# A change to a kernel

A Trainium2 kernel in raw Bass. Each change is traced through the code before it is run; then its result is given, and at the end why.

## The inputs

From the reference program:

~~~python
D_MODEL = 1024
BATCH = 1
SEQ = 128
DEPTH = 2
DEC_BATCH = 1
DEC_SEQ = 1024
PAST_LEN = 128
GRID_W = 64
MIXER_ORDER = ('rglru', 'pool')
N_MIXERS = len(MIXER_ORDER)
D_RNN = D_MODEL
N_LRU_BLOCKS = 4
LRU_BLOCK = D_RNN // N_LRU_BLOCKS
CONV_W = 4
CONV_LEFT = 2
LRU_C = 8.0
POOL_WINDOWS = (2, 4, 8, 16)
N_POOL_GROUPS = len(POOL_WINDOWS)
POOL_GROUP = D_MODEL // N_POOL_GROUPS
D_FF = -(-8 * D_MODEL // (3 * 256)) * 256
N_MOD = 6
EPS = 1e-6
POS_THETA = 10000.0
kernel_name = 'hybrid_rglru_pool_diffusion_step'
_drawn_inputs = setup_inputs
def setup_inputs(seed: int = 0) -> dict:
    key = jax.random.key(seed)
    ks = iter(jax.random.split(key, 48))
    d = D_MODEL
    def nrm(shape, scale):
        return jax.random.normal(next(ks), shape, jnp.float32) * scale
    def gain(shape):
        return 1.0 + nrm(shape, 0.05)
    def lru_lambda():
        u = jax.random.uniform(next(ks), (2, D_RNN), jnp.float32, 0.9, 0.999)
        a0 = u ** (1.0 / LRU_C)
        return jnp.log(a0) - jnp.log1p(-a0)
    inp = {}
    inp['x_prompt'] = nrm((BATCH, SEQ, d), 1.0)
    inp['x_sample'] = nrm((DEC_BATCH, DEC_SEQ, d), 1.0)
    inp['state_l0_rglru'] = nrm((DEC_BATCH, 2, D_RNN), 0.5)
    inp['c'] = nrm((DEC_BATCH, d), 1.0)
    inp['c_ctx'] = nrm((d,), 1.0)
    inp['l0_mod_w'] = nrm((d, N_MOD * d), 0.5 * d ** -0.5)
    inp['l0_mod_b'] = nrm((N_MOD * d,), 0.01)
    inp['l0_mix_pre_g'] = gain((d,))
    inp['l0_mix_post_g'] = gain((d,))
    inp['l0_w_in'] = nrm((d, 2 * D_RNN), d ** -0.5)
    inp['l0_conv_w'] = nrm((CONV_W, D_RNN), CONV_W ** -0.5)
    inp['l0_conv_b'] = nrm((D_RNN,), 0.01)
    inp['l0_gate_a_w'] = nrm((2, N_LRU_BLOCKS, LRU_BLOCK, LRU_BLOCK), LRU_BLOCK ** -0.5)
    inp['l0_gate_a_b'] = nrm((2, D_RNN), 0.01)
    inp['l0_gate_x_w'] = nrm((2, N_LRU_BLOCKS, LRU_BLOCK, LRU_BLOCK), LRU_BLOCK ** -0.5)
    inp['l0_gate_x_b'] = nrm((2, D_RNN), 0.01)
    inp['l0_lambda'] = lru_lambda()
    inp['l0_w_out'] = nrm((D_RNN, d), D_RNN ** -0.5)
    inp['l0_ffn_pre_g'] = gain((d,))
    inp['l0_ffn_post_g'] = gain((d,))
    inp['l0_ffn_w_in'] = nrm((d, 2 * D_FF), d ** -0.5)
    inp['l0_ffn_w_out'] = nrm((D_FF, d), D_FF ** -0.5)
    inp['l1_mod_w'] = nrm((d, N_MOD * d), 0.5 * d ** -0.5)
    inp['l1_mod_b'] = nrm((N_MOD * d,), 0.01)
    inp['l1_mix_pre_g'] = gain((d,))
    inp['l1_mix_post_g'] = gain((d,))
    inp['l1_pool_w'] = nrm((N_POOL_GROUPS, POOL_GROUP, POOL_GROUP), POOL_GROUP ** -0.5)
    inp['l1_pool_b'] = nrm((d,), 0.01)
    inp['l1_pool_scale'] = gain((d,))
    inp['l1_ffn_pre_g'] = gain((d,))
    inp['l1_ffn_post_g'] = gain((d,))
    inp['l1_ffn_w_in'] = nrm((d, 2 * D_FF), d ** -0.5)
    inp['l1_ffn_w_out'] = nrm((D_FF, d), D_FF ** -0.5)
    return inp
def setup_inputs(seed=0):
    import zlib
    import numpy as np
    out = dict(_drawn_inputs(seed))
    spreads = {}
    factors = {'state_l0_rglru': 8.0,
     'l0_mix_post_g': 4.17,
     'l0_gate_a_b': 36.849,
     'l0_gate_x_b': 8.0,
     'l0_ffn_pre_g': 3.031,
     'l0_ffn_post_g': 3.997,
     'l1_mod_b': 4.097,
     'l1_mix_pre_g': 4.377,
     'l1_mix_post_g': 4.257,
     'l1_pool_b': 35.158,
     'l1_pool_scale': 3.825,
     'l1_ffn_pre_g': 3.297,
     'l1_ffn_post_g': 4.248}
    for name, (base, spread) in spreads.items():
        noise = np.random.default_rng([zlib.crc32(name.encode()), seed]).standard_normal(out[name].shape)
        drawn = base * np.exp(spread * noise) if base else spread * noise
        out[name] = __import__('jax').numpy.asarray(drawn.astype(out[name].dtype))
    for name, factor in factors.items():
        out[name] = (out[name] * factor).astype(out[name].dtype)
    return out
~~~

## The kernel

This version passes the check below. Parts that the changes do not touch are left out, as marked.

~~~python
from contextlib import ExitStack
import numpy as np
import concourse.bass as bass
from concourse import mybir
F32 = mybir.dt.float32
F32R = mybir.dt.float32r
ALU = mybir.AluOpType
ACT = mybir.ActivationFunctionType
P = 128
D = 1024
KT = D // P
CTX = 128
LAT = 1024
T = CTX + LAT
NG = 3
GT = T // NG
DFF = 2816
HB = 2
NB = DFF // (HB * P)
# ... lines 20 to 70 left out
def landed_values():
    count, out = [0, 0], []
# ... lines 73 to 83 left out
O_XIN = 0
O_WOUT = O_XIN + 2 * T // P
O_FFN = [O_WOUT + 24, 0]
O_POOL = O_FFN[0] + 24 * NB
O_FFN[1] = O_POOL + 24
O_LAST = [start + 24 * (NB - 1) for start in O_FFN]
PAIRS = [0, 6 * NB]
# ... lines 91 to 100 left out
def program(nc, a, scratch_x, scratch_h, consts, outs):
    ctx = ExitStack()
    at = [(nc.sbuf_base + 31) // 32 * 32]
    def place(name, shape, dt, offset):
        return nc.alloc_sbuf_tensor_at(name, shape, dt, offset=offset)
# ... lines 106 to 116 left out
    mv_hi = place("mv_hi", [P, KT, T], F32R, r_hi)
    mv_lo = place("mv_lo", [P, KT, T], F32R, r_lo)
    x_old = place("x_old", [P, KT, T], F32, r_hi)
    wide = place("wide", [P, KT, T], F32, r_lo)
# ... lines 121 to 128 left out
    r_z = region(7 * T * 4)
    lru_a = place("lru_a", [P, 2, T], F32, r_z)
    lru_i = place("lru_i", [P, 2, T], F32, r_z + 2 * T * 4)
    lru_m = place("lru_m", [P, 2, T], F32, r_z + 4 * T * 4)
    lru_f = place("lru_f", [P, T], F32, r_z + 6 * T * 4)
    h_sum = place("h_sum", [P, 6, T], F32, r_z)
    hid_hi = place("hid_hi", [P, HB, T], F32R, r_z)
# ... lines 136 to 141 stand in the diff
    pool_d = place("pool_d", [P, 3, PL], F32, r_z)
    pool_g = place("pool_g", [P, 3, PL], F32, r_z + 3 * PL * 4)
    pos = place("pos", [P, NPOS], F32, r_z + 4 * D * 4)
    states_t = place("states_t", [16, P], F32, r_z + 6 * T * 4)
    acc = place("acc", [P, GT], F32, r_z + 7 * T * 4 - 2 * GT * 4)
    diag = place("diag", [P, GT], F32, r_z + 7 * T * 4 - GT * 4)
# ... lines 148 to 151 left out
    modv = place("modv", [P, 2, 48, 2], F32, region(2 * 96 * 4))
    coef = place("coef", [P, 2, 4, KT, 2], F32, region(2 * 4 * KT * 2 * 4))
# ... lines 154 to 159 left out
    with ctx:
        bank = [ctx.enter_context(nc.psum_tensor(f"bank{i}", [P, 512], F32)) for i in range(8)]
        NORM_BANK, MOD_BANK, T_BANKS = 6, 7, (4, 5, 7)
# ... lines 163 to 183 left out
        out_ready = sem("out_ready")
        out_taken = sem("out_taken")
        squares = sem("squares")
# ... lines 187 to 191 left out
        rstd_used = sem("rstd_used")
        t_ready, t_freed = sem("t_ready"), sem("t_freed")
        rstd_ready = sem("rstd_ready")
        x_new = sem("x_new")
        affine_ready = sem("affine_ready")
        mv_hi_done = sem("mv_hi_done")
        mv_ready = sem("mv_ready")
        x_stored = [sem(f"x_stored{g}") for g in range(NG)]
        x_loaded = [sem(f"x_loaded{g}") for g in range(NG)]
# ... lines 201 to 208 left out
        mixed_ready = sem("mixed_ready")
        gate_ready = sem("gate_ready")
        pair_ready = sem("pair_ready")
# ... lines 212 to 225 left out
        def group(t, g):
            return t[:, :, g * GT:(g + 1) * GT]
        def segments(g):
            return [(0, CTX, CTX_C), (CTX, GT, LAT_C)] if g == 0 else [(g * GT, (g + 1) * GT, LAT_C)]
        def released(w):
# ... lines 231 to 237 left out
            if item[0] == "pool":
                return out_ready, O_POOL + 24
            if item[0] in ("gate", "up"):
                return pair_ready, PAIRS[item[1]] + 6 * (item[2] + 1)
            return out_ready, O_FFN[item[1]] + 24 * (item[2] + 1)
        def slot(w):
            return w % 3
        def done_count(m):
# ... lines 246 to 251 stand in the diff
        @block.sync
        def _(sp):
# ... lines 254 to 335 left out
        def _(pe):
# ... lines 337 to 348 left out
            def as_split(n):
                def wait(part):
                    return lambda: pe.wait_ge(mv_ready, 4 * n + part + 1)
                return {2 * part: [wait(part)] for part in range(4)}
# ... lines 353 to 381 left out
            def norm_sum():
                n = sums[0]
                pe.wait_ge(acc_ready, n + 1)
                if n:
                    pe.wait_ge(rstd_used, n)
                for c in range(GT // P):
                    last = pe.matmul(bank[NORM_BANK][:, c:c + 1], acc[:, c * P:(c + 1) * P], ones[:, 0:1],
                                     start=True, stop=True)
                last.then_inc(sum_ready, 1)
                sums[0] += 1
            spreads = [0]
            def norm_spread():
                n = spreads[0]
                pe.wait_ge(diag_ready, n + 1)
                pe.matmul(bank[NORM_BANK][:, P:P + GT], ones[:, :], diag[:, :], start=True, stop=True
                          ).then_inc(spread_ready, 1)
                spreads[0] += 1
            def norm_both():
                norm_sum()
                norm_spread()
            def out_bank(n, i=None, per=0):
                free = bank_free(n)
                if free > 0:
                    pe.wait_ge(out_taken, free if i is None else i * per + free)
                return bank[out_bank_of(n)]
            def turn_x(t):
                pe.wait_ge(x_landed[t], 16)
                for half in range(2):
# ... lines 410 to 413 left out
                    last.then_inc(out_ready, 1)
# ... lines 415 to 437 left out
            pe.wait_ge(out_taken, O_WOUT)
            folds = {("branch", 2, 1): 8, ("branch", 2, 2): 9,
                     ("branch", 3, 0): 10, ("branch", 3, 1): 11, ("branch", 3, 2): 12}
            for item in MIX_PHASES:
# ... lines 442 to 459 left out
                for g in range(NG):
                    if (kind, n, g) in folds:
                        mod_fold(folds[kind, n, g])
                    for j in range(2):
                        if p >= 4:
                            pe.wait_ge(p_freed, p - 3)
                        product(bank[p % 4][:, 0:GT], columns(slot(w), j), moving_of(mv_hi, mv_lo, g), range(KT),
                                as_split(g) if item == ("rec", 0) and j == 0 else {}).then_inc(p_ready, 1)
                        p += 1
                if item == ("branch", 3):
                    pe.wait_ge(states_ready, 1)
                    pe.transpose(bank[NORM_BANK][0:16, 0:P], states[:, :], ident).then_inc(states_turned, 1)
# ... lines 472 to 480 stand in the diff
                        w = WEIGHT["w_out", m // 2]
                        pe.wait_ge(w_ready, w + 1)
                        product(out_bank(n)[:, 0:GT], columns(slot(w), m % 2), moving_of(mv_hi, mv_lo, g), range(KT),
                                as_split(NG + g) if (c, m) == (0, 0) else norms_at.get((c, g, m), {})
                                ).then_inc(out_ready, 1)
                        n += 1
                        done = n - O_WOUT
                        if done % 2 == 0 and 13 + done // 2 - 1 < 20:
                            mod_fold(13 + done // 2 - 1)
            def ffn_in(layer, b, g, j, i=None, gate_norms={}, up_norms={}):
                k = PAIRS[layer] + 6 * b + 2 * g + j
                wg, wu = WEIGHT["gate", layer, b], WEIGHT["up", layer, b]
                def at_round(v, per):
                    return v if i is None else i * per + v
                if g == 0 and j == 0:
                    pe.wait_ge(w_ready, at_round(wg + 1, 6))
                if k >= 2:
                    pe.wait_ge(silu_done, at_round(k - 1, 12))
                product(bank[2 * (k % 2)][:, 0:GT], columns(slot(wg), j), moving_of(mv_hi, mv_lo, g), range(KT),
                        gate_norms).then_inc(gate_ready, 1)
                if g == 0 and j == 0:
                    pe.wait_ge(w_ready, at_round(wu + 1, 6))
                if k >= 2:
                    pe.wait_ge(hid_ready, at_round(k - 1, 12))
                product(bank[2 * (k % 2) + 1][:, 0:GT], columns(slot(wu), j), moving_of(mv_hi, mv_lo, g), range(KT),
                        up_norms).then_inc(pair_ready, 1)
            def ffn_out(layer, b, g, m, i=None):
                n = O_FFN[layer] + 24 * b + KT * g + m
                wd = WEIGHT["down", layer, b]
                def at_round(v, per):
                    return v if i is None else i * per + v
                if m == 0:
                    if g == 0:
                        pe.wait_ge(w_ready, at_round(wd + 1, 6))
                    pe.wait_ge(hid_split, at_round(PAIRS[layer] + 6 * b + 2 * g + 2, 12))
                product(out_bank(n, i, 48)[:, 0:GT], columns(slot(wd), m, kt=HB), moving_of(hid_hi, hid_lo, g),
                        range(HB)).then_inc(out_ready, 1)
            def ffn_block(layer, b, i=None):
                m0, count = block_mods(layer, b)
                for g in range(NG):
                    for j in range(HB):
                        ffn_in(layer, b, g, j, i)
                        nth = 2 * g + j - 3
                        if 0 <= nth < count:
                            mod_fold(m0 + nth, i)
# ... lines 526 to 539 stand in the diff
                    for m in range(KT):
                        ffn_out(layer, 0, g, m)
                    if layer == 0 and g < 2:
                        mod_fold(20 + g)
            def ffn_rest(layer):
                with pe.Fori(0, LOOPS) as i:
# ... lines 546 to 574 stand in the diff
            pe.wait_ge(pool_ready_d, len(POOL_D))
            pe.wait_ge(pool_ready_g, len(POOL_G))
            def pool_out(g, m):
                gi, j = m // 2, m % 2
                product(out_bank(O_POOL + KT * g + m)[:, 0:GT],
                        lambda k: [t[:, slot(w), (gi * 2 + k) * 2 * P + j * P:(gi * 2 + k) * 2 * P + (j + 1) * P]
# ... lines 581 to 592 stand in the diff
                    ffn_in(1, NB - 1, g, j)
            pe.wait_ge(hid_split, PAIRS[1] + 6 * NB)
            def turn_y(g):
                pe.wait_ge(x_new, KT * (3 * NG + g + 1))
# ... lines 597 to 617 left out
        def _(act):
# ... lines 619 to 638 left out
            def split_hi(w, i=None):
# ... lines 640 to 643 left out
                if w >= 3:
                    s, v = released(w - 3)
                    act.wait_ge(s, v if i is None else i * (12 if s is pair_ready else 48) + v)
                elif w == 0:
# ... lines 648 to 657 stand in the diff
                act.activation(var[:, :], var[:, :], ACT.Sqrt).then_inc(rstd_ready, 1)
                stats[0] += 1
            affines = [0]
            def norm_hi(g):
                for part in range(4):
                    affines[0] += 1
                    act.wait_ge(affine_ready, affines[0])
# ... lines 665 to 681 stand in the diff
            act.wait_ge(out_ready, O_WOUT)
            for g in range(NG):
                norm_hi(g)
            def evacuate(item):
# ... lines 686 to 695 left out
                for g in range(NG):
# ... lines 697 to 699 left out
                    for j in range(2):
# ... lines 701 to 709 left out
                        else:
                            c0 = LP + g * GT - CTX
                            act.activation(rec[:, j, c0:c0 + GT], src[:, 0:GT], ACT.Copy).then_inc(p_freed, 1)
# ... lines 713 to 717 left out
            def gates(n):
                p = P_START["gates", n]
                for j in range(2):
                    for d in range(2):
# ... lines 722 to 727 left out
                        for dst, bias in ((lru_a, V_BA), (lru_i, V_BX)):
                            for g in range(NG):
                                act.wait_ge(p_ready, p + 1)
                                act.activation(dst[:, d, g * GT:(g + 1) * GT], bank[p % 4][:, 0:GT], ACT.Sigmoid,
                                               bias=vec[:, bias + col:bias + col + 1]).then_inc(p_freed, 1)
# ... lines 733 to 753 left out
            for g in range(NG):
                for t0, t1 in ((0, 2), (2, 8)):
                    act.wait_ge(mixed_ready, t1)
                    s0 = MIXED_AT[t0]
                    act.activation(group(mv_hi, g)[:, t0:t1], group(mixed, g)[:, s0:s0 + t1 - t0], ACT.Copy
                                   ).then_inc(mv_hi_done, 1)
# ... lines 760 to 762 left out
            def ffn_evacuate(layer, b, g, i=None, js=range(HB)):
                def at_round(v, per):
                    return v if i is None else i * per + v
                for j in js:
                    k = PAIRS[layer] + 6 * b + 2 * g + j
                    act.wait_ge(gate_ready, at_round(k + 1, 12))
                    if k >= 2:
                        act.wait_ge(hid_split, at_round(k - 1, 12))
                    act.activation(hid[:, k % 2, :], bank[2 * (k % 2)][:, 0:GT], ACT.Silu).then_inc(silu_done, 1)
                    act.wait_ge(hid_ready, at_round(k + 1, 12))
                    if b:
                        act.wait_ge(out_ready, at_round(O_FFN[layer] + 24 * (b - 1) + KT * (g + 1), 48))
                    act.activation(hid_hi[:, j, g * GT:(g + 1) * GT], hid[:, k % 2, :], ACT.Copy
                                   ).then_inc(hid_hi_done, 1)
            def ffn_block(layer, b, i=None, last=False):
                w = WEIGHT["gate", layer, b]
                split_hi(w + 2, i)
                for g in range(NG):
                    ffn_evacuate(layer, b, g, i)
# ... lines 782 to 800 stand in the diff
            def ffn_rest(layer):
                with act.Fori(0, LOOPS) as i:
                    ffn_block(layer, 1, i)
# ... lines 804 to 814 stand in the diff
                    if i:
                        act.wait_ge(begun, i)
                    k = tiles[i]
                    scale = 1.0 / WINDOWS[k // 2]
                    act.activation(buf[:, 0, PAD:PAD + CTX], wide[:, k, 0:CTX], ACT.Copy, scale=scale)
                    act.activation(buf[:, 0, 2 * PAD + CTX:2 * PAD + T], wide[:, k, CTX:T], ACT.Copy, scale=scale
# ... lines 821 to 823 left out
            act.wait_ge(affine_ready, affines[0])
# ... lines 825 to 828 left out
            for _, eng, i in sorted([(8 * i, "d", i) for i in range(len(POOL_D))] +
                                    [(12 * i, "g", i) for i in range(len(POOL_G))]):
                tiles, done, hi, of = ((POOL_D, pooled_d, pool_hi_d, of_d) if eng == "d" else
                                       (POOL_G, pooled_g, pool_hi_g, of_g))
# ... lines 833 to 840 stand in the diff
                    if t >= 4:
                        act.wait_ge(y_stored[t % 4], 16 * (t // 4))
                    for half in range(2):
                        n = 2 * t + half
                        act.wait_ge(t_ready, n + 1)
# ... lines 846 to 852 stand in the diff
            take_turned(NG - 1)
        @block.vector
        def _(dve):
# ... lines 856 to 902 left out
            def norm_stats(g):
                n = stats[0]
                dve.wait_ge(sum_ready, n + 1)
                link(dve.tensor_scalar(var[:, :], bank[NORM_BANK][:, 0:GT // P], 1.0 / D, EPS, ALU.mult, ALU.add))
                dve.reciprocal(var[:, :], var[:, :]).then_inc(var_ready, 1)
                dve.wait_ge(rstd_ready, n + 1)
                if n:
                    dve.wait_ge(spread_ready, n)
                dve.tensor_tensor(diag[:, :].rearrange("p (c t) -> p c t", t=P),
                                  ident.unsqueeze(1).to_broadcast([P, GT // P, P]),
                                  var[:, :].unsqueeze(2).to_broadcast([P, GT // P, P]), ALU.mult).then_inc(diag_ready, 1)
                dve.wait_ge(spread_ready, n + 1)
                stats[0] += 1
            rstd = bank[NORM_BANK][:, P:P + GT]
# ... lines 917 to 920 left out
            def times_rstd(out, g, then=lambda m: None):
                done = None
                for m in range(KT + 1):
                    if m < KT:
                        ins = dve.tensor_tensor(group(out, g)[:, m], group(y, g)[:, m], rstd, ALU.mult)
                        if m == KT - 1:
                            ins.then_inc(rstd_used, 1)
# ... lines 928 to 930 left out
                    if m:
                        if done is None:
                            dve.wait_ge(rstd_used, stats[0])
# ... lines 934 to 938 left out
            def post_norm(g, layer, n):
                norm_stats(g)
                loads[g] += 1
                dve.wait_ge(x_loaded[g], 16 * loads[g])
                def residual(k):
                    for t0, t1, c in segments(g):
                        ins = dve.scalar_tensor_tensor(out=y[:, k, t0:t1], in0=y[:, k, t0:t1],
                                                       scalar=coef[:, layer, n, k, c:c + 1], in1=x_old[:, k, t0:t1],
                                                       op0=ALU.mult, op1=ALU.add)
                    ins.then_inc(x_new, 1)
                times_rstd(y, g, residual)
            def affine(g, layer, n, shift, k):
                for t0, t1, c in segments(g):
                    ins = dve.tensor_scalar(wide[:, k, t0:t1], wide[:, k, t0:t1], coef[:, layer, n, k, c:c + 1],
                                            modv[:, layer, shift + k, c:c + 1], ALU.mult, ALU.add)
                if k % 2:
                    ins.then_inc(affine_ready, 1)
# ... lines 956 to 961 stand in the diff
                    dve.wait_ge(out_ready, n + 1)
                    src = bank[out_bank_of(n)][:, :].rearrange("p (k t) -> p k t", k=4)
# ... lines 964 to 966 left out
                    elif half == 0:
# ... lines 968 to 981 left out
                    ins.then_inc(out_taken, 1)
# ... lines 983 to 990 left out
            dve.wait_ge(out_taken, O_WOUT)
# ... lines 992 to 1016 left out
            dve.tensor_scalar(half_rate, s, 8.0, None, ALU.mult).then_inc(rate_ready, 1)
            for g in range(NG):
                dve.wait_ge(x_stored[g], 16)
# ... lines 1020 to 1038 left out
            def lru_step(s):
# ... lines 1040 to 1061 left out
                if d == 1:
                    dve.tensor_tensor(iv, lru_f[:, :], iv, ALU.add).then_inc(h_ready, 1)
# ... lines 1064 to 1072 left out
            for n in range(4):
                dve.wait_ge(h_loaded[n], 16)
                dve.wait_ge(p_freed, P_START["branch", n] + 6)
                for j in range(2):
                    k = MIXED_AT[2 * n + j]
                    dve.tensor_tensor(mixed[:, k, :], mixed[:, k, :], h_sum[:, 2 * (n % 3) + j, :], ALU.mult
                                      ).then_inc(mixed_ready, 1)
                for m in ((8, 9), (10, 11), (12,), (13, 14))[n]:
                    if m == 14:
                        dve.wait_ge(mixed_ready, KT)
                    mod_sum(m)
            def take_y(n, m, g):
                dve.wait_ge(out_ready, n + 1)
                dve.tensor_copy(y[:, m, g * GT:(g + 1) * GT], bank[out_bank_of(n)][:, 0:GT]).then_inc(out_taken, 1)
            def wout(c, g, ms=range(4)):
                for m in ms:
                    take_y(O_WOUT + 12 * c + 4 * g + m, 4 * c + m, g)
            def ffn_hidden(layer, b, g, i=None, js=range(HB)):
                def at_round(v, per):
                    return v if i is None else i * per + v
                for j in js:
                    k = PAIRS[layer] + 6 * b + 2 * g + j
                    dve.wait_ge(silu_done, at_round(k + 1, 12))
                    dve.wait_ge(pair_ready, at_round(k + 1, 12))
                    h = hid[:, k % 2, :]
                    dve.tensor_tensor(h, h, bank[2 * (k % 2) + 1][:, 0:GT], ALU.mult).then_inc(hid_ready, 1)
                    dve.wait_ge(hid_hi_done, at_round(k + 1, 12))
                    v = slice(g * GT, (g + 1) * GT)
                    dve.tensor_tensor(hid_lo[:, j, v], h, hid_hi[:, j, v].bitcast(F32), ALU.subtract
                                      ).then_inc(hid_split, 1)
            def ffn_add(layer, b, g, i=None):
                def at_round(v, per):
                    return v if i is None else i * per + v
                for m in range(KT):
                    n = O_FFN[layer] + 24 * b + KT * g + m
                    dve.wait_ge(out_ready, at_round(n + 1, 48))
                    dst, src = y[:, m, g * GT:(g + 1) * GT], bank[out_bank_of(n)][:, 0:GT]
                    if b == 0:
                        if m == 0:
                            dve.wait_ge(x_stored[g], 16 * (2 if layer == 0 else 4))
                        dve.tensor_copy(dst, src).then_inc(out_taken, 1)
                    else:
                        dve.wait_ge(out_taken, at_round(n - 23, 48))
                        dve.tensor_tensor(dst, dst, src, ALU.add).then_inc(out_taken, 1)
            def ffn_block(layer, b, i=None):
                m0, count = block_mods(layer, b)
                for g in range(NG):
                    for j in range(HB):
                        ffn_hidden(layer, b, g, i, js=[j])
                        nth = 2 * g + j - 1
                        if 0 <= nth < count:
                            mod_sum(m0 + nth, i)
                for g in range(NG):
                    ffn_add(layer, b, g, i)
            def ffn(layer, taking):
# ... lines 1128 to 1143 stand in the diff
                if layer == 0:
                    mod_sum(21)
# ... lines 1146 to 1159 left out
            def taking_wout(norm):
                if norm == "post 0":
                    wout(1, 0)
                    mod_take(0, 16, 40, 20)
# ... lines 1164 to 1173 stand in the diff
            gate_coef(0, 3, 40, G_FFNPOST)
            mod_take(1, 0, 48, 48)
# ... lines 1176 to 1179 left out
            ffn_add(0, NB - 1, 0)
            post_norm(0, 0, 3)
# ... lines 1182 to 1190 stand in the diff
                k = POOL_D[i]
                dve.wait_ge(pool_hi_d, i + 1)
                dve.tensor_tensor(mv_lo[:, k, :], y[:, k, :], mv_hi[:, k, :].bitcast(F32), ALU.subtract
# ... lines 1194 to 1201 left out
            def take_pooled(g):
                for m in range(KT):
                    n = O_POOL + KT * g + m
                    dve.wait_ge(out_ready, n + 1)
                    dve.tensor_scalar(y[:, m, g * GT:(g + 1) * GT], bank[out_bank_of(n)][:, 0:GT],
                                      vec[:, V_POOLB + m:V_POOLB + m + 1], vec[:, V_PSCALE + m:V_PSCALE + m + 1],
                                      ALU.add, ALU.mult).then_inc(out_taken, 1)
# ... lines 1209 to 1223 left out
        def _(pool):
# ... lines 1225 to 1229 left out
            def split_lo(w, i=None):
                item = next(x for x, n in WEIGHT.items() if n == w)
                q = Q[item]
                pool.wait_ge(w_hi_ready, w + 1 if i is None else i * 6 + (w + 1))
                pool.tensor_tensor(w_lo[:, slot(w), :], raw[:, q % 2, :], w_hi[:, slot(w), :].bitcast(F32),
# ... lines 1235 to 1248 stand in the diff
                        link(ins)
                sums[0] += 1
            def norm_lo(g):
                for part in range(4):
                    his[0] += 1
                    pool.wait_ge(mv_hi_done, his[0])
# ... lines 1255 to 1277 stand in the diff
            def u_split_lo(n, j):
                pool.wait_ge(u_hi_done, 2 * n + j + 1)
                pool.tensor_tensor(u_lo[:, j, :], u[:, j, :], u_hi[:, j, :].bitcast(F32), ALU.subtract
# ... lines 1281 to 1304 left out
            pool.wait_ge(mixed_ready, 2)
            pool.dma_start(h_sum[:, 0:2, :], scratch_h[:, 6:8, :]).then_inc(h_loaded[3], 16)
            split_next(("branch", 3))
            for g in range(NG):
                for t0, t1 in ((0, 2), (2, 8)):
                    his[0] += 1
                    pool.wait_ge(mv_hi_done, his[0])
                    s0 = MIXED_AT[t0]
                    ins = pool.tensor_tensor(group(mv_lo, g)[:, t0:t1], group(mixed, g)[:, s0:s0 + t1 - t0],
                                             group(mv_hi, g)[:, t0:t1].bitcast(F32), ALU.subtract)
                    ins.then_inc(mv_ready, (t1 - t0) // 2)
# ... lines 1316 to 1333 stand in the diff
                w = WEIGHT["gate", layer, b]
                split_lo(w + 2, i)
                if w + 3 in WEIGHTS:
                    split_lo(w + 3, i)
                    split_lo(w + 4, i)
            def ffn_rest(layer):
                with pool.Fori(0, LOOPS) as i:
                    ffn_block(layer, 1, i)
# ... lines 1342 to 1354 stand in the diff
            def pool_split(i):
                k = POOL_G[i]
                pool.wait_ge(pool_hi_g, i + 1)
                pool.tensor_tensor(mv_lo[:, k, :], y[:, k, :], mv_hi[:, k, :].bitcast(F32), ALU.subtract
                                   ).then_inc(pool_ready_g, 1)
            pool.memset(pool_g[:, 0, :], 0.0).then_inc(pool_pads_g, 1)
            for i, k in enumerate(POOL_G):
                pool.wait_ge(pool_src_g, i + 1)
                pool_tile(pool, pool_g, wide, y, const, k, link, pool_begun_g, i + 1, pooled_g)
# ... lines 1364 to 1378 stand in the diff
    c0, l0 = PAD, 2 * PAD + CTX
    src, dst, span, size = 0, 1, 1, PL
# ... lines 1381 to 1384 left out
        ins = eng.tensor_tensor(buf[:, dst, 0:size], buf[:, src, 0:size], buf[:, src, span:span + size], ALU.add)
# ... lines 1386 to 1393 left out
    for start, size in ((c0, CTX), (l0, LAT)):
        first = start - w // 2
        ins = eng.tensor_tensor(buf[:, src, first:first + left], buf[:, src, first:first + left],
                                const[:, e0:e0 + left], ALU.mult)
# ... lines 1398 to 1402 left out
    for start, t0, size in ((c0, 0, CTX), (l0, CTX, LAT)):
        first = start - w // 2
        ins = eng.tensor_tensor(out[:, k, t0:t0 + size], buf[:, src, first:first + size], h[:, k, t0:t0 + size],
                                ALU.subtract)
# ... lines 1407 to 1419 left out
    for layer in range(2):
# ... lines 1421 to 1424 left out
    for layer in range(2):
# ... lines 1426 to 1453 left out
def kernel(**inputs):
# ... lines 1455 to 1463 left out
    scratch_x = nc.dram_tensor("residual", [P, KT, T], F32).ap()
# ... lines 1465 to 1469 left out
~~~

## The check

Each version is built for the chip and then run in the instruction-level simulator with its race detector on. The run must end, and the outputs must be finite and agree with the reference within bounds. A version can fail by a data race, a semaphore race, a deadlock, NaN or inf, wrong values, a read of memory that it has not written, or a refusal by the build. The simulator fills memory that was never written with NaN and refuses most reads of bytes that still belong to an earlier tile.

## Change 1, to the kernel above

~~~diff
--- before.py
+++ after.py
@@ -136,6 +136,7 @@
     hid_lo = place("hid_lo", [P, HB, T], F32R, r_z + HB * T * 4)
     hid = place("hid", [P, 2, GT], F32, r_z + 2 * HB * T * 4)
     stage = place("stage", [P, 3, P], F32, r_z)
+    first_squares = place("first_squares", [P, KT, GT], F32, r_z)
     mod_sum_norms = place("mod_sum_norms", [P, 2, 2, 2 * P], F32, r_z + 2 * HB * T * 4 + 2 * GT * 4)
     mod_sum_branch = place("mod_sum_branch", [P, 2, 2, 2 * P], F32, r_z + 6 * T * 4 + P * 4)
     y_stage = place("y_stage", [P, 4, D], F32, r_raw)
@@ -246,6 +247,8 @@
             return (MOD_TURNS.index(m) if m < FIRST_MODS else m) + 1
         def mod_sums(m):
             return (mod_sum_branch if 8 <= m < 14 else mod_sum_norms)[:, (m - DIRECT) % 2]
+        def norm_squares_of(g, first):
+            return first_squares if first else group(wide, g)
         def grow(base, step, i, odd):
             return base + step * odd if i is None else base + step * odd + i * (2 * step)
         block = ctx.enter_context(nc.Block())
@@ -472,9 +475,9 @@
             n = O_WOUT
             pe.wait_ge(p_freed, P_TOTAL)
             pe.wait_ge(states_out, 1)
-            norms_at = {(1, 1, 5): {3: [norm_sum]}, (1, 1, 6): {0: [norm_spread]},
-                        (1, 2, 4): {1: [norm_sum], 6: [norm_spread]},
-                        (1, 2, 7): {1: [norm_sum], 6: [norm_spread]}}
+            norms_at = {(1, 1, 4): {6: [norm_sum]}, (1, 1, 5): {1: [norm_spread]},
+                        (1, 2, 4): {2: [norm_sum], 6: [norm_spread]},
+                        (1, 2, 6): {5: [norm_sum]}, (1, 2, 7): {1: [norm_spread]}}
             for c in range(2):
                 for g in range(NG):
                     for m in range(4 * c, 4 * c + 4):
@@ -526,14 +529,14 @@
                 for g in range(NG):
                     for m in range(KT):
                         ffn_out(layer, b, g, m, i)
-            def ffn_first(layer, split):
-                norm = {0: [norm_sum], 5: [norm_spread]}
+            def ffn_first(layer, split, up0={}, gate1={}, up1={}):
                 pe.wait_ge(out_taken, O_FFN[layer] - 4)
-                ffn_in(layer, 0, 0, 0, gate_norms=as_split(split), up_norms=norm)
-                pe.wait_ge(out_taken, O_FFN[layer])
-                ffn_in(layer, 0, 0, 1, up_norms=norm)
-                ffn_in(layer, 0, 1, 0, gate_norms=as_split(split + 1))
-                ffn_in(layer, 0, 1, 1, gate_norms=norm)
+                ffn_in(layer, 0, 0, 0, gate_norms=as_split(split), up_norms=up0)
+                pe.wait_ge(out_taken, O_FFN[layer] - 2)
+                ffn_in(layer, 0, 0, 1, gate_norms=gate1, up_norms=up1)
+                norm_both()
+                ffn_in(layer, 0, 1, 0, gate_norms=as_split(split + 1), up_norms={6: [norm_sum]})
+                ffn_in(layer, 0, 1, 1, gate_norms={3: [norm_spread]})
                 ffn_in(layer, 0, 2, 0, gate_norms=as_split(split + 2))
                 ffn_in(layer, 0, 2, 1)
                 for g in range(NG):
@@ -546,29 +549,27 @@
                     ffn_block(layer, 1, i)
                     ffn_block(layer, 2, i)
                 ffn_block(layer, NB - 2)
-            ffn_first(0, 2 * NG)
+            ffn_first(0, 2 * NG, gate1={2: [norm_sum], 6: [norm_spread]})
             ffn_rest(0)
             for g in range(NG):
                 for j in range(HB):
                     ffn_in(0, NB - 1, g, j)
-            def two_groups(out):
+            def outputs_and_norms(out):
                 for m in range(KT):
                     out(0, m)
-                for m in range(3):
+                for m in range(6):
                     out(1, m)
-                norm_sum()
-                for m in range(3, 5):
+                norm_both()
+                for m in range(6, KT):
                     out(1, m)
-                norm_spread()
-                for m in range(5, KT):
-                    out(1, m)
+                for m in range(6):
+                    out(2, m)
+                norm_both()
+                for m in range(6, KT):
+                    out(2, m)
             pe.wait_ge(hid_split, PAIRS[0] + 6 * NB)
-            two_groups(lambda g, m: ffn_out(0, NB - 1, g, m))
-            norm_both()
-            for m in range(KT):
-                ffn_out(0, NB - 1, 2, m)
-            for g in range(1, NG):
-                norm_both()
+            outputs_and_norms(lambda g, m: ffn_out(0, NB - 1, g, m))
+            for norm in range(4):
                 norm_both()
             w = WEIGHT["pool",]
             pe.wait_ge(w_ready, w + 1)
@@ -581,12 +582,8 @@
                                    for t in (w_hi, w_lo)],
                         lambda k: [t[:, 2 * gi + k, g * GT:(g + 1) * GT] for t in (mv_hi, mv_lo)],
                         range(2)).then_inc(out_ready, 1)
-            two_groups(pool_out)
-            norm_both()
-            for m in range(KT):
-                pool_out(2, m)
-            norm_both()
-            ffn_first(1, 3 * NG)
+            outputs_and_norms(pool_out)
+            ffn_first(1, 3 * NG, up0={0: [norm_sum], 4: [norm_spread]}, up1={3: [norm_sum], 7: [norm_spread]})
             ffn_rest(1)
             for g in range(NG):
                 for j in range(HB):
@@ -648,10 +645,10 @@
                     act.wait_ge(mod_done, done_count(STAGED - 1))
                 act.activation(w_hi[:, slot(w), :], raw[:, q % 2, :], ACT.Copy).then_inc(w_hi_ready, 1)
             stats = [0]
-            def norm_squares(g, sem_of, count):
+            def norm_squares(g, sem_of, count, first=False):
                 for m in range(KT):
                     act.wait_ge(sem_of, count(m))
-                    act.activation(group(wide, g)[:, m], group(y, g)[:, m], ACT.Square).then_inc(squares, 1)
+                    act.activation(norm_squares_of(g, first)[:, m], group(y, g)[:, m], ACT.Square).then_inc(squares, 1)
             def norm_root():
                 n = stats[0]
                 act.wait_ge(var_ready, n + 1)
@@ -665,17 +662,29 @@
                     v = slice(2 * part, 2 * part + 2)
                     act.activation(group(mv_hi, g)[:, v], group(wide, g)[:, v], ACT.Copy).then_inc(mv_hi_done, 1)
             news = [0]
-            def post_norm(g, taken):
-                norm_squares(g, out_taken, lambda m: taken(g, m))
-                norm_root()
-            def pre_norm(g, split=True):
+            stores = [0] * NG
+            def store_x(g):
+                act.dma_start(group(scratch_x, g), group(y, g)).then_inc(x_stored[g], 16)
+                stores[g] += 1
+            def load_x(g, free, count):
+                act.wait_ge(x_stored[g], 16 * stores[g])
+                act.wait_ge(free, count)
+                act.dma_start(group(x_old, g), group(scratch_x, g)).then_inc(x_loaded[g], 16)
+            def new_squares(g):
                 norm_squares(g, x_new, lambda m, n=news[0]: KT * n + m + 1)
                 news[0] += 1
-                norm_root()
-                if split:
-                    norm_hi(g)
+                store_x(g)
+            def norm_hi_shifted(g, layer, shift):
+                for k in range(KT):
+                    affines[0] += 1
+                    act.wait_ge(affine_ready, affines[0])
+                    for t0, t1, c in segments(g):
+                        ins = act.activation(mv_hi[:, k, t0:t1], wide[:, k, t0:t1], ACT.Identity,
+                                             bias=modv[:, layer, shift + k, c:c + 1])
+                    ins.then_inc(mv_hi_done, 1)
             for g in range(NG):
                 norm_squares(g, out_taken, lambda m: 6 * (g + 1))
+                store_x(g)
             for g in range(NG):
                 norm_root()
             split_hi(0)
@@ -782,19 +791,36 @@
                 if w + 3 in WEIGHTS:
                     split_hi(w + 3, i)
                     split_hi(w + 4, i)
-            def ffn_first(layer, taken):
+            def ffn_first(layer, taken, free):
                 w = WEIGHT["gate", layer, 0]
-                post_norm(0, taken)
-                pre_norm(0)
-                post_norm(1, taken)
+                def post_squares(g):
+                    load_x(g, out_ready, free(g))
+                    norm_squares(g, out_taken, lambda m: taken(g, m))
+                if layer == 0:
+                    act.wait_ge(mixed_ready, KT)
+                    norm_squares(0, out_taken, lambda m: O_WOUT + (m if m < 4 else 8 + m) + 1, first=True)
+                    load_x(0, out_ready, free(0))
+                else:
+                    post_squares(0)
+                norm_root()
+                new_squares(0)
+                post_squares(1)
+                norm_root()
+                norm_hi_shifted(0, layer, 24)
+                norm_root()
                 split_hi(w + 1)
-                pre_norm(1)
+                post_squares(2)
+                new_squares(1)
+                norm_root()
+                ffn_evacuate(layer, 0, 0)
+                new_squares(2)
+                norm_root()
+                norm_hi_shifted(1, layer, 24)
                 split_hi(w + 2)
-                ffn_evacuate(layer, 0, 0, js=[0])
-                post_norm(2, taken)
-                ffn_evacuate(layer, 0, 0, js=[1])
-                pre_norm(2)
-                ffn_evacuate(layer, 0, 1)
+                ffn_evacuate(layer, 0, 1, js=[0])
+                norm_root()
+                norm_hi_shifted(2, layer, 24)
+                ffn_evacuate(layer, 0, 1, js=[1])
                 ffn_evacuate(layer, 0, 2)
                 split_hi(w + 3)
                 split_hi(w + 4)
@@ -804,11 +830,24 @@
                     ffn_block(layer, 2, i)
                 ffn_block(layer, NB - 2)
                 ffn_block(layer, NB - 1)
-            ffn_first(0, lambda g, m: O_WOUT + 12 + 4 * (g + 1))
+            ffn_first(0, lambda g, m: O_WOUT + 12 + 4 * (g + 1), lambda g: O_WOUT + 12 + 4 * (g + 1))
             ffn_rest(0)
             for g in range(NG):
-                post_norm(g, lambda g, m: O_LAST[0] + KT * g + m + 1)
-                pre_norm(g, split=False)
+                load_x(g, pair_ready, PAIRS[0] + 6 * NB)
+            def last_squares(layer, g):
+                norm_squares(g, out_taken, lambda m: O_LAST[layer] + KT * g + m + 1)
+            last_squares(0, 0)
+            norm_root()
+            new_squares(0)
+            last_squares(0, 1)
+            norm_root()
+            last_squares(0, 2)
+            norm_root()
+            new_squares(1)
+            norm_root()
+            new_squares(2)
+            norm_root()
+            norm_root()
             affines[0] += 4 * NG
             def pool_source(i, tiles, buf, src, begun):
                 if i < len(tiles):
@@ -833,8 +872,10 @@
                 pool_source(i + 1, *of)
                 act.wait_ge(done, i + 1)
                 act.activation(mv_hi[:, tiles[i], :], y[:, tiles[i], :], ACT.Copy).then_inc(hi, 1)
-            ffn_first(1, lambda g, m: O_POOL + KT * g + (m | 1) + 1)
+            ffn_first(1, lambda g, m: O_POOL + KT * g + (m | 1) + 1, lambda g: O_POOL + KT * (g + 1))
             ffn_rest(1)
+            for g in range(NG):
+                load_x(g, pair_ready, PAIRS[1] + 6 * NB)
             act.wait_ge(w_ready, len(WEIGHTS))
             def take_turned(g):
                 for t in range(3 * g, 3 * g + 3):
@@ -846,7 +887,7 @@
                         act.activation(y_stage[:, t % 4, 4 * half * P:4 * (half + 1) * P], bank[T_BANKS[n % 3]][:, :],
                                        ACT.Copy).then_inc(t_freed, 1)
             for g in range(NG):
-                norm_squares(g, out_taken, lambda m: O_LAST[1] + KT * g + m + 1)
+                last_squares(1, g)
                 if g:
                     take_turned(g - 1)
                 norm_root()
@@ -956,6 +997,32 @@
             def pre_norm(g, layer, n, shift):
                 norm_stats(g)
                 times_rstd(wide, g, lambda k: affine(g, layer, n, shift, k))
+            pre_splits = [0]
+            def pre_norm_split(g, layer, n, shift):
+                norm_stats(g)
+                def lo(k):
+                    dve.wait_ge(mv_hi_done, HI_BEFORE_FFN + KT * pre_splits[0] + k + 1)
+                    for t0, t1, c in segments(g):
+                        ins = dve.scalar_tensor_tensor(out=mv_lo[:, k, t0:t1], in0=wide[:, k, t0:t1],
+                                                       scalar=modv[:, layer, shift + k, c:c + 1],
+                                                       in1=mv_hi[:, k, t0:t1].bitcast(F32),
+                                                       op0=ALU.add, op1=ALU.subtract)
+                    if k % 2:
+                        ins.then_inc(mv_ready, 1)
+                    elif k == KT - SPLIT_LAG:
+                        ins.then_inc(rstd_used, 1)
+                for k in range(KT):
+                    for t0, t1, c in segments(g):
+                        ins = dve.scalar_tensor_tensor(out=wide[:, k, t0:t1], in0=y[:, k, t0:t1],
+                                                       scalar=coef[:, layer, n, k, c:c + 1],
+                                                       in1=rstd[:, t0 - g * GT:t1 - g * GT],
+                                                       op0=ALU.mult, op1=ALU.mult)
+                    ins.then_inc(affine_ready, 1)
+                    if k >= SPLIT_LAG - 1:
+                        lo(k - SPLIT_LAG + 1)
+                for k in range(KT - SPLIT_LAG + 1, KT):
+                    lo(k)
+                pre_splits[0] += 1
             def take_x(t):
                 for half in range(2):
                     n = 2 * t + half
@@ -1128,16 +1195,16 @@
                 taking("post 0")
                 post_norm(0, layer, 1)
                 taking("pre 0")
-                pre_norm(0, layer, 2, 24)
+                pre_norm_split(0, layer, 2, 24)
                 taking("post 1")
                 post_norm(1, layer, 1)
-                taking("pre 1")
-                pre_norm(1, layer, 2, 24)
-                ffn_hidden(layer, 0, 0, js=[0])
+                taking("post 2")
                 post_norm(2, layer, 1)
-                ffn_hidden(layer, 0, 0, js=[1])
-                pre_norm(2, layer, 2, 24)
-                ffn_hidden(layer, 0, 1)
+                ffn_hidden(layer, 0, 0)
+                pre_norm_split(1, layer, 2, 24)
+                ffn_hidden(layer, 0, 1, js=[0])
+                pre_norm_split(2, layer, 2, 24)
+                ffn_hidden(layer, 0, 1, js=[1])
                 if layer == 0:
                     mod_sum(20)
                 ffn_hidden(layer, 0, 2)
@@ -1164,10 +1231,8 @@
                     gate_coef(0, 1, 16, G_MIXPOST)
                     scale_coef(0, 2, 32, G_FFNPRE)
                 elif norm == "pre 0":
-                    wout(1, 1, [0, 1])
-                elif norm == "post 1":
-                    wout(1, 1, [2, 3])
-                elif norm == "pre 1":
+                    wout(1, 1)
+                elif norm == "post 2":
                     wout(1, 2)
             ffn(0, taking_wout)
             mod_take(0, 40, 48, 48)
@@ -1182,9 +1247,10 @@
             ffn_add(0, NB - 1, 1)
             pre_norm(0, 1, 0, 0)
             ffn_add(0, NB - 1, 2)
-            for g in range(1, NG):
-                post_norm(g, 0, 3)
-                pre_norm(g, 1, 0, 0)
+            post_norm(1, 0, 3)
+            post_norm(2, 0, 3)
+            pre_norm(1, 1, 0, 0)
+            pre_norm(2, 1, 0, 0)
             for g in range(NG):
                 dve.wait_ge(x_stored[g], 16 * 3)
             def pool_split(i):
@@ -1235,14 +1301,14 @@
                                    ALU.subtract).then_inc(w_ready, 1)
             his = [0]
             sums = [0]
-            def norm_acc(g):
+            def norm_acc(g, first=False):
                 n = sums[0]
+                tiles = norm_squares_of(g, first)
                 for m in range(1, KT):
                     pool.wait_ge(squares, KT * n + m + 1)
                     if m == 1 and n:
                         pool.wait_ge(sum_ready, n)
-                    ins = pool.tensor_tensor(acc[:, :], group(wide, g)[:, 0] if m == 1 else acc[:, :],
-                                             group(wide, g)[:, m], ALU.add)
+                    ins = pool.tensor_tensor(acc[:, :], tiles[:, 0] if m == 1 else acc[:, :], tiles[:, m], ALU.add)
                     if m == KT - 1:
                         ins.then_inc(acc_ready, 1)
                     else:
@@ -1255,23 +1321,8 @@
                     v = slice(2 * part, 2 * part + 2)
                     pool.tensor_tensor(group(mv_lo, g)[:, v], group(wide, g)[:, v],
                                        group(mv_hi, g)[:, v].bitcast(F32), ALU.subtract).then_inc(mv_ready, 1)
-            stores = [0] * NG
-            news = [0]
-            def store_x(g, first=False):
-                if first:
-                    pool.wait_ge(out_taken, 6 * (g + 1))
-                else:
-                    news[0] += KT
-                    pool.wait_ge(x_new, news[0])
-                pool.dma_start(group(scratch_x, g), group(y, g)).then_inc(x_stored[g], 16)
-                stores[g] += 1
-            def load_x(g, free):
-                pool.wait_ge(x_stored[g], 16 * stores[g])
-                pool.wait_ge(out_ready, free)
-                pool.dma_start(group(x_old, g), group(scratch_x, g)).then_inc(x_loaded[g], 16)
             for g in range(NG):
                 norm_acc(g)
-                store_x(g, first=True)
             split_lo(0)
             for g in range(NG):
                 norm_lo(g)
@@ -1316,18 +1367,16 @@
             split_lo(WEIGHT["w_out", 2])
             split_lo(WEIGHT["w_out", 3])
             split_lo(WEIGHT["gate", 0, 0])
-            def ffn_first(layer, free):
+            def ffn_first(layer):
                 w = WEIGHT["gate", layer, 0]
-                for g in range(NG):
-                    load_x(g, free(g))
-                    norm_acc(g)
-                    if g == 1:
-                        split_lo(w + 1)
-                    norm_acc(g)
-                    store_x(g)
-                    norm_lo(g)
-                    if g == 1:
-                        split_lo(w + 2)
+                norm_acc(0, first=layer == 0)
+                norm_acc(0)
+                norm_acc(1)
+                split_lo(w + 1)
+                norm_acc(2)
+                norm_acc(1)
+                norm_acc(2)
+                split_lo(w + 2)
                 split_lo(w + 3)
                 split_lo(w + 4)
             def ffn_block(layer, b, i=None):
@@ -1342,13 +1391,10 @@
                     ffn_block(layer, 2, i)
                 ffn_block(layer, NB - 2)
                 ffn_block(layer, NB - 1)
-            ffn_first(0, lambda g: O_WOUT + 12 + 4 * (g + 1))
+            ffn_first(0)
             ffn_rest(0)
-            for g in range(NG):
-                load_x(g, O_LAST[0] + KT * (g + 1))
+            for g in (0, 0, 1, 2, 1, 2):
                 norm_acc(g)
-                norm_acc(g)
-                store_x(g)
             for g in range(NG):
                 pool.wait_ge(x_stored[g], 16 * 3)
             pool.wait_ge(states_stored, 16)
@@ -1364,15 +1410,16 @@
                 if i:
                     pool_split(i - 1)
             pool_split(len(POOL_G) - 1)
-            ffn_first(1, lambda g: O_POOL + KT * (g + 1))
+            ffn_first(1)
             ffn_rest(1)
             for g in range(NG):
-                load_x(g, O_LAST[1] + KT * (g + 1))
                 norm_acc(g)
 NEXT_GRANULES = {("rec", 0): [1], ("rec", 1): [2, 3], ("rec", 2): [4, 5], ("rec", 3): [6, 7],
                  ("branch", 0): [8, 9], ("branch", 1): [10], ("branch", 2): [11, 12], ("branch", 3): [13]}
 WEIGHTS = set(WEIGHT.values())
 MIXED_AT = [6, 7, 0, 1, 2, 3, 4, 5]
+HI_BEFORE_FFN = 4 * NG + 2 * NG
+SPLIT_LAG = 4
 POOL_D, POOL_G = (7, 6, 5, 3, 1), (4, 2, 0)
 def pool_tile(eng, buf, h, out, const, k, link, begun, nth, done):
     w = WINDOWS[k // 2]
~~~

### Trace

1. Hunks in order.
   - Placement: `first_squares` [P,8,384] F32 at `r_z`, and `norm_squares_of`.
   - PE: `norms_at` moves. `ffn_first` waits `O_FFN[layer] - 2` instead of `O_FFN[layer]`. `two_groups` becomes `outputs_and_norms`.
   - ACT: takes over `store_x`/`load_x` (`x_stored`, `x_loaded`), gains `norm_hi_shifted`, and reorders squares and roots.
   - DVE: adds `pre_norm_split` (`affine_ready`, `mv_hi_done`, `mv_ready`, `rstd_used`), and the norm order becomes post0, pre0, post1, post2, pre1, pre2. `wout` takings move.
   - Pool: loses stores, loads and `norm_lo` in the FFN. `norm_acc` order is 0,0,1,2,1,2.
   - Constants: `HI_BEFORE_FFN` = 18, `SPLIT_LAG` = 4.

2. `first_squares` covers 8*384 = 3072 floats from `r_z`. It overlaps `h_sum` slots 0 to 2, `hid_hi` (0 to 2304) and part of `hid_lo`. `acc` starts at 8064-768 = 7296, and `mod_sum_norms` lies above 4608. Are the `h_sum` readers finished? ACT runs `act.wait_ge(mixed_ready, KT)`, and the multiplications make exactly 8 increments. Is it read before `hid_hi` is written? ACT's first evacuation follows `norm_root()` of post0, whose `var_ready` needs `sum_ready`, hence `acc_ready`, hence Pool's reads. Closed.

3. First squares, count `O_WOUT + (m if m < 4 else 8 + m) + 1`. For m=0, `take_y(O_WOUT+0)` gives +1. For m=3 it is +4. For m=4, c=1, g=0 is n = O_WOUT+12 and the count is +13. For m=7 it is +16. All match. The squares avoid `wide`, which is `mv_lo` and still feeds the matmuls.

4. `x_old` is `mv_hi`. `load_x(0)` waits `out_ready` O_WOUT+16, the last product on group 0. Groups 1 and 2 wait +20 and +24. `post_squares` writes `wide` group g only after the same wait. Layer 1 waits O_POOL+8(g+1), the last pool product on group g. After each FFN the wait is `pair_ready` 66 or 132. The last up product is the last reader of `mv_hi`/`mv_lo`, since down products read `hid_hi`/`hid_lo`. Absolute counts hold: the Fori adds 12 per trip over 4 trips.

5. Stores. `new_squares` waits all eight `x_new` values before `store_x`. The first store follows `out_taken` 6(g+1). Stores per group reach 1, 2, 3, 4, matching the DVE waits 16, 32, 48, 64. Could a reload meet an older store? `load_x` waits `16 * stores[g]`, and the next store follows `x_new`, which follows `x_loaded`. The Trainium skill says a dependent DMA must wait for the first one's full completion count, which this does.

6. Order of the six norms. ACT roots in `ffn_first`: after the post0 squares; after new0 and post1 squares (pre0); after hi 0 (post1); after post2 and new1 squares (post2); after evacuation and new2 squares (pre1); last pre2. Squares order is post0, new0, post1, post2, new1, new2. Pool accumulates 0,0,1,2,1,2. DVE agrees. PE layer 0: three in `norms_at`, one in `gate1`, `norm_both`, and a split sum/spread. PE layer 1: two in `outputs_and_norms`, then up0, up1, `norm_both`, split. Six each.

7. Progress in layer 0.
   - post0 at (1,1,4) needs relative outputs through 15, already issued and taken.
   - pre0 sits in (1,2,4). DVE's `wout(1, 1)` needs outputs 16 to 19, issued before.
   - post1 sits in (1,2,6)/(1,2,7). DVE must leave `pre_norm_split(0)`, whose `lo` needs ACT's `norm_hi_shifted(0)`, which follows root pre0.
   - `wout(1, 2)` comes next and satisfies O_FFN-2. ACT has `split_hi(w + 1)` after root post1, and PE's up0 waits for it only after the post1 sum and spread. No cycle.
   - post2 in gate1 needs `post_squares(2)` on ACT and, for its root, `new_squares(1)`. `x_new` of group 1 is already made.
   - Evacuation k=0,1 meets `ffn_hidden(layer, 0, 0)` after `post_norm(2)`. pre1 root follows `new_squares(2)`.
   - pre2: the sum sits in k=2's up product. DVE handles hidden k=2 after that product, then `pre_norm_split(2)`. The spread is in k=3's gate at round 3, which waits on neither k=3 evacuation nor k=3 hidden. Closed.

8. `outputs_and_norms` lets out(1,0) to out(1,5) issue before `norm_both`, while DVE has taken only group 0. Six banks must be free. The map is left out. The deleted code issued five before its spread, so at least five exist. All starts (18, 306, O_LAST) are multiples of 6. O_FFN-4 freeing banks 0,1 and O_FFN-2 freeing banks 2,3 fit a six-bank cycle. Under it out(1,5) reuses the bank of out(0,7), taken by then, and out(2,5) that of out(1,7), taken before pre0. The lines deciding this are unseen.

9. Do the final two outputs lose ordering with the removed full `out_taken` wait? PE later waits `hid_split`, which DVE increments after `wout(1, 2)` in layer 0. In layer 1 the spread of post1 or post2 comes after the group 2 taking. The layer 1 taking function is unprinted. The old PE order forced group 2 by "post 1", a call still present.

10. `pre_norm_split` counts. `mv_hi_done` is 12+6 = 18 before, then 8 per group. The first wait is 19, the last in layer 0 is 42, and layer 1 starts at 43. The pool-mixer copies increment other semaphores. `affine_ready` goes 12, 36, then ACT's `+= 4 * NG` gives 48, matching `pre_norm`. `mv_ready` is 24 before, and PE's `as_split(6)` waits 25. Layer 1 begins at 36 and `as_split(9)` waits 37. The increment at `k % 2` covers tiles 2part and 2part+1.

11. Pool's old `mv_ready` increments against DVE's new ones: PE waited for 24 at c=0, g=2 before the outputs that lead to DVE's first increment. They are ordered.

12. `rstd_used`: the branch `elif k == KT - SPLIT_LAG` fires for k=4, which is even, so once. `lo(4)` is issued after the k=7 product reading `rstd`, and the Vector queue is FIFO. Before the norm bank is rewritten PE waits this count. Total per norm stays one.

13. `lo(k)` writes `mv_lo` over `wide` at the same address. ACT's read is closed by `mv_hi_done`, which follows `affine_ready`, so the Vector read-after-write has a semaphore chain too. The read of `y` is covered by squares of `x_new` feeding `sum_ready`. Operands: one PSUM input (`rstd`) with SBUF `y`, [P,1] scalars; the other form has two SBUF inputs both at partition 0. hi rounds `wide+shift` and lo is the remainder, as before.

14. After layer 0: ACT roots and squares read post0, new0, post1, post2, new1, new2. DVE has post1, post2, pre1, pre2 after the pre0 step. PE gives two plus four. `x_new` order is 0,1,2, and `turn_y` still counts from 9 groups.

15. Weighing: no printed line yields a fault. The riskiest new accesses are `first_squares` over `h_sum`, closed by `act.wait_ge(mixed_ready, KT)`, and the six outputs ahead of `norm_both`, which fit a six-bank cycle whose definition is unseen. The forecast is that the version passes.

Verdict before the run: it passes the check (chance of passing: 80 in 100).

### Result

The version deadlocked.

~~~text
DeadlockException: Deadlock detected!
simulate(): machine quiescent with 9 timeline(s) still parked — deadlock:
  Core 0: PL waits for ACT, ACT waits for DVE, DVE waits for PE, PE waits for PL.
  The program has branches, so an instruction said to be still to come may never run.
  Core 0: PL is stuck at I-15170 (TensorTensor, kernel.py:1300): w_hi_ready (Sem121) is 51 and must be >= 52. ACT I-10220 (Activation, kernel.py:646) would add 1, but comes 2 instructions after I-10217, where ACT is stuck; 13 more instructions would add to it.
  Core 0: ACT is stuck at I-10217 (Activation, kernel.py:655): var_ready (Sem142) is 17 and must be >= 18. DVE I-13679 (Reciprocal, kernel.py:948) would add 1, but comes 1 instruction after I-13677, where DVE is stuck; 6 more instructions would add to it.
  Core 0: DVE is stuck at I-13677 (TensorScalarPtr, kernel.py:947): sum_ready (Sem141) is 17 and must be >= 18. PE I-6275 (Matmult, kernel.py:391) would add 1, but comes 4 instructions after I-6271, where PE is stuck; 6 more instructions would add to it.
  Core 0: PE is stuck at I-6271 (EventSemaphore, just before kernel.py:391): w_ready (Sem122) is 51 and must be >= 52. PL I-15170 (TensorTensor, kernel.py:1300) would add 1, but PL is stuck at it; 13 more instructions would add to it.
  Core 0: SP is stuck at I-15375 (FusedRegOps, jus
~~~

## Trying a fix

Sums 1 to 3 serve the first norms; the next twelve end with the pool mixer's pre2. In layer 1, 16 and 17 lie in `outputs_and_norms`, so `sum_ready` 18 is post1. Change 1 puts its `norm_sum` in `up0`, but `ffn_in` waits `w_ready` 52 before that product. Pool's `split_lo(w + 1)` needs `w_hi_ready` 52; ACT runs `split_hi(w + 1)` after post1's `norm_root`, which needs `var_ready` 18 and hence that sum. The SP line is cut. Layer 0 escapes: its post1 sum is in (1, 2, 6). The sum must precede the up wait; the spread need not. Round 7 of the gate product does this. Moving `split_hi` would also advance it in layer 0, against a `released` count for `w_out` that is not printed.

~~~diff
--- before.py
+++ after.py
@@ -530,7 +530,7 @@
                     for m in range(KT):
                         ffn_out(layer, b, g, m, i)
-            def ffn_first(layer, split, up0={}, gate1={}, up1={}):
+            def ffn_first(layer, split, gate0={}, up0={}, gate1={}, up1={}):
                 pe.wait_ge(out_taken, O_FFN[layer] - 4)
-                ffn_in(layer, 0, 0, 0, gate_norms=as_split(split), up_norms=up0)
+                ffn_in(layer, 0, 0, 0, gate_norms={**as_split(split), **gate0}, up_norms=up0)
                 pe.wait_ge(out_taken, O_FFN[layer] - 2)
                 ffn_in(layer, 0, 0, 1, gate_norms=gate1, up_norms=up1)
@@ -584,5 +584,6 @@
                         range(2)).then_inc(out_ready, 1)
             outputs_and_norms(pool_out)
-            ffn_first(1, 3 * NG, up0={0: [norm_sum], 4: [norm_spread]}, up1={3: [norm_sum], 7: [norm_spread]})
+            ffn_first(1, 3 * NG, gate0={7: [norm_sum]}, up0={4: [norm_spread]},
+                      up1={3: [norm_sum], 7: [norm_spread]})
             ffn_rest(1)
             for g in range(NG):
~~~

At the stall Pool was past post1's `norm_acc(1)` and DVE past pre0's `rstd_used`, so the moved sum can run. It frees the root, `split_hi(w + 1)`, `split_lo(w + 1)` and then the up product with the spread. Round 7 collides with no `as_split` key, and counts stay the same. The later layer 1 norms follow layer 0's order. What remains is code after the stall, with the end of layer 1 partly unprinted; a pass is likely. Chance of passing: 86 in 100.

The patched version passed the check.

The run confirms that moving post 1's sum ahead of the up product's wait ends the stall, and that nothing after it fails the check; the patched version was not run on a chip. It cures the fault. It gives up only the place of that sum inside layer 1's first up product, and the spread stays there. ACT's order of `norm_root()` and `split_hi(w + 1)` is another place to mend.

## Why change 1 failed

The deciding rule comes from the code: each engine's waits stand in program order, and every instruction that could still supply a missing count comes, in its own engine's order, at or after the point where that engine is stuck. A chip would hang too (not run).

Before the change, `two_groups(pool_out)` and the two `norm_both()` calls gave three norms ahead of layer 1's FFN, so post 1 needed no up weight.

The trace in hindsight. Step 7 is titled "Progress in layer 0", and it closed `split_hi(w + 1)` with "PE's up0 waits for it only after the post1 sum and spread. No cycle." That holds for layer 0 alone, where `ffn_first(0, ...)` passes no `up0`.

No step traced progress through `ffn_first(1, ...)`. Step 6 had already set down the fact needed: in layer 1 two norms are in `outputs_and_norms`, "then up0". It compared only order and totals and never asked what PE waits for before reaching `up0`. The lines that answer this, in `ffn_in` and in ACT's `ffn_first`, are printed.

Step 15's "no printed line yields a fault" is therefore false. The risks it ranked, `first_squares` and the bank cycle, are not what the message reports, and the patched version passed with both untouched.

To carry over. When a norm's matmuls are moved inside a later product, list the waits that stand before that product and check, for every layer's argument set, that no engine supplies them only after the norm's own result.
